# Start-up of the first projection column group: weight tiles of unit 0 loaded, split and multiplied in half-tiles, with the g_mix load moved to the scalar queue

A Trainium2 kernel in raw Bass, reviewed for correctness before it was run.

## The reference

~~~python
import math
import jax, jax.numpy as jnp
from jax import lax
import numpy as np
D_MODEL = 2048
BATCH = 1
SEQ = 256
DEPTH = 1
N_BRANCH = 4
BRANCH_W = D_MODEL // N_BRANCH
NSA_HEADS = 8
NSA_KV_GROUPS = 2
NSA_HEAD_DIM = BRANCH_W // NSA_HEADS
CMP_LEN = 32
CMP_STRIDE = 16
SLC_BLOCK = 64
SLC_TOP_N = 16
WIN = 512
Q_BLOCK = 128
S5_GROUP = 16
S5_GROUPS = BRANCH_W // S5_GROUP
S5_STATE = 64
POOL_WINDOWS = (2, 4, 8, 16)
POOL_GROUPS = len(POOL_WINDOWS)
POOL_GROUP = BRANCH_W // POOL_GROUPS
RET_HEADS = 4
RET_HEAD_DIM = BRANCH_W // RET_HEADS
RET_CHUNK = 128
D_FF = 4 * D_MODEL
PLE_DIM = 256
NORM_EPS = 1e-6
NEG_INF = -1e30
FORCE_BONUS = 1e4
NSA_Q_COLS = NSA_HEADS * NSA_HEAD_DIM
NSA_KV_COLS = 6 * NSA_KV_GROUPS * NSA_HEAD_DIM
NSA_GATE_COLS = 3 * NSA_HEADS
SPLIT_SIZES = (NSA_Q_COLS, NSA_KV_COLS, NSA_GATE_COLS, BRANCH_W, BRANCH_W,
               BRANCH_W, BRANCH_W, BRANCH_W, BRANCH_W, N_BRANCH * D_MODEL)
IN_COLS = sum(SPLIT_SIZES)
kernel_name = "hybrid_nsa_s5_pool_retention_block"
def rms_norm(x, g):
    x32 = x.astype(jnp.float32)
    y = x32 * lax.rsqrt(jnp.mean(x32 * x32, axis=-1, keepdims=True) + NORM_EPS)
    return (y * g.astype(jnp.float32)).astype(x.dtype)
def masked_softmax(s, mask, axis):
    s = jnp.where(mask, s, NEG_INF)
    e = jnp.exp(s - jnp.max(s, axis=axis, keepdims=True)) * mask
    return e / jnp.maximum(jnp.sum(e, axis=axis, keepdims=True), 1e-30)
def nsa_mixer(q, kv, gates, w_cmp_k, w_cmp_v):
    B, S, _ = q.shape
    H, G, dh = NSA_HEADS, NSA_KV_GROUPS, NSA_HEAD_DIM
    R = H // G
    f32 = jnp.float32
    q = q.reshape(B, S, G, R, dh)
    kv6 = kv.reshape(B, S, 6, G, dh)
    k_cmp, v_cmp, k_slc, v_slc, k_win, v_win = [kv6[:, :, i] for i in range(6)]
    gates = jax.nn.sigmoid(gates.astype(f32)).reshape(B, S, 3, G, R)
    scale = dh ** -0.5
    n_cmp = (S - CMP_LEN) // CMP_STRIDE + 1
    blk_idx = jnp.arange(n_cmp)[:, None] * CMP_STRIDE + jnp.arange(CMP_LEN)[None, :]
    kc = jnp.einsum('bnlgd,lde->bnge', k_cmp[:, blk_idx], w_cmp_k)
    vc = jnp.einsum('bnlgd,lde->bnge', v_cmp[:, blk_idx], w_cmp_v)
    cmp_end = blk_idx[:, -1]
    n_slc = S // SLC_BLOCK
    top_n = min(SLC_TOP_N, n_slc)
    slc_start = jnp.arange(n_slc) * SLC_BLOCK
    overlap = ((blk_idx[:, 0][:, None] < slc_start[None, :] + SLC_BLOCK)
               & (cmp_end[:, None] >= slc_start[None, :])).astype(f32)
    ks_blocks = k_slc.reshape(B, n_slc, SLC_BLOCK, G, dh).transpose(0, 3, 1, 2, 4)
    vs_blocks = v_slc.reshape(B, n_slc, SLC_BLOCK, G, dh).transpose(0, 3, 1, 2, 4)
    b_ix = jnp.arange(B)[:, None, None, None]
    g_ix = jnp.arange(G)[None, :, None, None]
    k_win_p = jnp.pad(k_win, ((0, 0), (WIN, 0), (0, 0), (0, 0)))
    v_win_p = jnp.pad(v_win, ((0, 0), (WIN, 0), (0, 0), (0, 0)))
    def query_block(c):
        start = c * Q_BLOCK
        t = start + jnp.arange(Q_BLOCK)
        qb = lax.dynamic_slice_in_dim(q, start, Q_BLOCK, axis=1)
        gb = lax.dynamic_slice_in_dim(gates, start, Q_BLOCK, axis=1)
        s = jnp.einsum('bqgrd,bngd->bgrqn', qb, kc).astype(f32) * scale
        p_cmp = masked_softmax(s, cmp_end[None, :] <= t[:, None], axis=-1)
        o_cmp = jnp.einsum('bgrqn,bngd->bqgrd', p_cmp.astype(vc.dtype), vc)
        imp = jnp.einsum('bgrqn,nj->bgqj', p_cmp, overlap)
        j = jnp.arange(n_slc)
        forced = (j[None, :] == 0) | (j[None, :] == (t // SLC_BLOCK)[:, None])
        valid = slc_start[None, :] <= t[:, None]
        imp = jnp.where(valid, imp + jnp.where(forced, FORCE_BONUS, 0.0), NEG_INF)
        _, sel = lax.top_k(imp, top_n)
        ks = ks_blocks[b_ix, g_ix, sel]
        vs = vs_blocks[b_ix, g_ix, sel]
        s = jnp.einsum('bqgrd,bgqnld->bgrqnl', qb, ks).astype(f32) * scale
        key_pos = sel[..., None] * SLC_BLOCK + jnp.arange(SLC_BLOCK)
        mask = (key_pos <= t[:, None, None])[:, :, None]
        p_slc = masked_softmax(s, mask, axis=(-2, -1))
        o_slc = jnp.einsum('bgrqnl,bgqnld->bqgrd', p_slc.astype(vs.dtype), vs)
        kw = lax.dynamic_slice_in_dim(k_win_p, start, Q_BLOCK + WIN, axis=1)
        vw = lax.dynamic_slice_in_dim(v_win_p, start, Q_BLOCK + WIN, axis=1)
        pos = start - WIN + jnp.arange(Q_BLOCK + WIN)
        mask = ((pos[None, :] <= t[:, None]) & (pos[None, :] > t[:, None] - WIN)
                & (pos[None, :] >= 0))
        s = jnp.einsum('bqgrd,bkgd->bgrqk', qb, kw).astype(f32) * scale
        p_win = masked_softmax(s, mask, axis=-1)
        o_win = jnp.einsum('bgrqk,bkgd->bqgrd', p_win.astype(vw.dtype), vw)
        o = (gb[:, :, 0, :, :, None] * o_cmp + gb[:, :, 1, :, :, None] * o_slc
             + gb[:, :, 2, :, :, None] * o_win)
        return o.astype(q.dtype)
    out = lax.map(query_block, jnp.arange(S // Q_BLOCK))
    return out.transpose(1, 0, 2, 3, 4, 5).reshape(B, S, H * dh)
def _linear_recurrence(l, r):
    a_l, b_l = l
    a_r, b_r = r
    return a_l * a_r, a_r * b_l + b_r
def s5_mixer(u, a_re, a_im, log_dt, b_re, b_im, c_re, c_im, d_skip, w_glu):
    B, S, _ = u.shape
    f32 = jnp.float32
    u32 = u.astype(f32).reshape(B, S, S5_GROUPS, S5_GROUP)
    A = lax.complex(a_re.astype(f32), a_im.astype(f32))
    dt = jnp.exp(log_dt.astype(f32))[:, None]
    A_bar = jnp.exp(A * dt)
    Bm = lax.complex(b_re.astype(f32), b_im.astype(f32))
    B_bar = ((A_bar - 1.0) / A)[..., None] * Bm
    Bu = jnp.einsum('gnc,bsgc->bsgn', B_bar, u32.astype(jnp.complex64))
    a = jnp.broadcast_to(A_bar, Bu.shape)
    _, h = lax.associative_scan(_linear_recurrence, (a, Bu), axis=1)
    Cm = lax.complex(c_re.astype(f32), c_im.astype(f32))
    y = jnp.real(jnp.einsum('gcn,bsgn->bsgc', Cm, h))
    y = y + d_skip.astype(f32).reshape(S5_GROUPS, S5_GROUP) * u32
    y = jax.nn.gelu(y).reshape(B, S, BRANCH_W).astype(u.dtype)
    ga, gb = jnp.split(y @ w_glu, 2, axis=-1)
    return ga * jax.nn.sigmoid(gb)
def pool_mixer(u, w_pool, pool_scale):
    B, S, _ = u.shape
    f32 = jnp.float32
    u32 = u.astype(f32).reshape(B, S, POOL_GROUPS, POOL_GROUP)
    csum = jnp.concatenate([jnp.zeros((B, 1, POOL_GROUPS, POOL_GROUP), f32),
                            jnp.cumsum(u32, axis=1)], axis=1)
    t = jnp.arange(S)
    pooled = []
    for gi, w in enumerate(POOL_WINDOWS):
        cg = csum[:, :, gi]
        lower = jnp.concatenate([jnp.zeros((B, w - 1, POOL_GROUP), f32), cg[:, :S - w + 1]], axis=1)
        count = jnp.minimum(t + 1, w).astype(f32)[:, None]
        pooled.append((cg[:, 1:] - lower) / count)
    pooled = jnp.stack(pooled, axis=2)
    y = jnp.einsum('bsgc,gcd->bsgd', (pooled - u32).astype(u.dtype), w_pool)
    return y.reshape(B, S, BRANCH_W) * pool_scale
def _rotate_every_two(x):
    x1 = x[..., ::2]
    x2 = x[..., 1::2]
    return jnp.stack((-x2, x1), axis=-1).reshape(x.shape)
def retention_mixer(q, k, v, gate):
    B, S, _ = q.shape
    H, dh, C = RET_HEADS, RET_HEAD_DIM, RET_CHUNK
    f32 = jnp.float32
    q = q.astype(f32).reshape(B, S, H, dh)
    k = k.astype(f32).reshape(B, S, H, dh)
    v = v.astype(f32).reshape(B, S, H, dh)
    angle = jnp.repeat(1.0 / (10000.0 ** jnp.linspace(0.0, 1.0, dh // 2)), 2)
    ang = jnp.arange(S, dtype=f32)[:, None] * angle[None, :]
    sin, cos = jnp.sin(ang)[:, None, :], jnp.cos(ang)[:, None, :]
    q = q * cos + _rotate_every_two(q) * sin
    k = (k * cos + _rotate_every_two(k) * sin) * dh ** -0.5
    n_ch = S // C
    def chunks(x):
        return x.reshape(B, n_ch, C, H, dh).transpose(1, 0, 3, 2, 4)
    log_g = jnp.log(1.0 - 2.0 ** (-5.0 - jnp.arange(H, dtype=f32)))
    idx = jnp.arange(C, dtype=f32)
    rel = idx[:, None] - idx[None, :]
    decay = jnp.where(rel >= 0, jnp.exp(jnp.maximum(rel, 0.0)[None] * log_g[:, None, None]), 0.0)
    xi = jnp.exp((idx + 1.0)[None, :] * log_g[:, None])[..., None]
    zeta = jnp.exp((C - 1.0 - idx)[None, :] * log_g[:, None])[..., None]
    g_chunk = jnp.exp(C * log_g)[:, None, None]
    def step(state, inp):
        qc, kc, vc = inp
        inner = jnp.einsum('bhnm,bhme->bhne', jnp.einsum('bhnd,bhmd->bhnm', qc, kc) * decay, vc)
        cross = jnp.einsum('bhnd,bhde->bhne', qc, state) * xi
        state = state * g_chunk + jnp.einsum('bhmd,bhme->bhde', kc * zeta, vc)
        return state, inner + cross
    state0 = jnp.zeros((B, H, dh, dh), f32)
    _, y = lax.scan(step, state0, (chunks(q), chunks(k), chunks(v)))
    y = y.transpose(1, 0, 3, 2, 4).reshape(B, S, H, dh)
    y = y * lax.rsqrt(jnp.mean(y * y, axis=-1, keepdims=True) + NORM_EPS)
    return (jax.nn.silu(gate.astype(f32)) * y.reshape(B, S, H * dh)).astype(gate.dtype)
def setup_inputs(seed: int = 0) -> dict:
    key = jax.random.key(seed)
    ks = jax.random.split(key, 32)
    f32 = jnp.float32
    L = DEPTH
    def nrm(k, shape, scale):
        return jax.random.normal(k, shape, f32) * scale
    return {
        "x": nrm(ks[0], (BATCH, SEQ, D_MODEL), 1.0),
        "p": nrm(ks[1], (DEPTH, BATCH, SEQ, PLE_DIM), 1.0),
        "g_mix": 1.0 + nrm(ks[2], (L, D_MODEL), 0.1),
        "w_in": nrm(ks[3], (L, D_MODEL, IN_COLS), D_MODEL ** -0.5),
        "w_cmp_k": nrm(ks[4], (L, CMP_LEN, NSA_HEAD_DIM, NSA_HEAD_DIM), (CMP_LEN * NSA_HEAD_DIM) ** -0.5),
        "w_cmp_v": nrm(ks[5], (L, CMP_LEN, NSA_HEAD_DIM, NSA_HEAD_DIM), (CMP_LEN * NSA_HEAD_DIM) ** -0.5),
        "s5_a_re": -0.5 + nrm(ks[6], (L, S5_GROUPS, S5_STATE), 0.01),
        "s5_a_im": math.pi * jnp.arange(S5_STATE, dtype=f32)[None, None, :] + nrm(ks[7], (L, S5_GROUPS, S5_STATE), 0.01),
        "s5_log_dt": jax.random.uniform(ks[8], (L, S5_GROUPS), f32, math.log(1e-3), math.log(1e-1)),
        "s5_b_re": nrm(ks[9], (L, S5_GROUPS, S5_STATE, S5_GROUP), (2 * S5_GROUP) ** -0.5),
        "s5_b_im": nrm(ks[10], (L, S5_GROUPS, S5_STATE, S5_GROUP), (2 * S5_GROUP) ** -0.5),
        "s5_c_re": nrm(ks[11], (L, S5_GROUPS, S5_GROUP, S5_STATE), (2 * S5_STATE) ** -0.5),
        "s5_c_im": nrm(ks[12], (L, S5_GROUPS, S5_GROUP, S5_STATE), (2 * S5_STATE) ** -0.5),
        "s5_d": nrm(ks[13], (L, BRANCH_W), 1.0),
        "s5_w_glu": nrm(ks[14], (L, BRANCH_W, 2 * BRANCH_W), BRANCH_W ** -0.5),
        "pool_w": nrm(ks[15], (L, POOL_GROUPS, POOL_GROUP, POOL_GROUP), POOL_GROUP ** -0.5),
        "pool_scale": 1.0 + nrm(ks[16], (L, BRANCH_W), 0.1),
        "w_branch": nrm(ks[17], (L, N_BRANCH, BRANCH_W, D_MODEL), BRANCH_W ** -0.5),
        "w_out": nrm(ks[18], (L, D_MODEL, D_MODEL), D_MODEL ** -0.5),
        "g_mlp": 1.0 + nrm(ks[19], (L, D_MODEL), 0.1),
        "w_mlp_up": nrm(ks[20], (L, D_MODEL, D_FF), D_MODEL ** -0.5),
        "w_mlp_down": nrm(ks[21], (L, D_FF, D_MODEL), D_FF ** -0.5),
        "w_ple_gate": nrm(ks[22], (L, D_MODEL, D_MODEL), D_MODEL ** -0.5),
        "w_ple_proj": nrm(ks[23], (L, PLE_DIM, D_MODEL), PLE_DIM ** -0.5),
        "g_final": 1.0 + nrm(ks[24], (D_MODEL,), 0.1),
    }
def reference(x, p, g_mix, w_in, w_cmp_k, w_cmp_v, s5_a_re, s5_a_im, s5_log_dt, s5_b_re, s5_b_im,
              s5_c_re, s5_c_im, s5_d, s5_w_glu, pool_w, pool_scale, w_branch, w_out, g_mlp,
              w_mlp_up, w_mlp_down, w_ple_gate, w_ple_proj, g_final):
    B, S, D = x.shape
    offsets = [0]
    for size in SPLIT_SIZES:
        offsets.append(offsets[-1] + size)
    h = x
    for i in range(DEPTH):
        u = rms_norm(h, g_mix[i])
        z = u @ w_in[i]
        (z_nsa_q, z_nsa_kv, z_nsa_g, z_s5, z_pool, z_rq, z_rk, z_rv, z_rg, z_merge) = [
            z[..., offsets[j]:offsets[j + 1]] for j in range(len(SPLIT_SIZES))]
        o_nsa = nsa_mixer(z_nsa_q, z_nsa_kv, z_nsa_g, w_cmp_k[i], w_cmp_v[i])
        o_s5 = s5_mixer(z_s5, s5_a_re[i], s5_a_im[i], s5_log_dt[i], s5_b_re[i], s5_b_im[i],
                        s5_c_re[i], s5_c_im[i], s5_d[i], s5_w_glu[i])
        o_pool = pool_mixer(z_pool, pool_w[i], pool_scale[i])
        o_ret = retention_mixer(z_rq, z_rk, z_rv, z_rg)
        merge_gates = jax.nn.sigmoid(z_merge.reshape(B, S, N_BRANCH, D))
        merged = jnp.zeros_like(h)
        for j, o in enumerate((o_nsa, o_s5, o_pool, o_ret)):
            merged = merged + merge_gates[:, :, j] * (o @ w_branch[i, j])
        h = h + merged @ w_out[i]
        v = rms_norm(h, g_mlp[i])
        h = h + jnp.square(jax.nn.relu(v @ w_mlp_up[i])) @ w_mlp_down[i]
        h = h + jax.nn.sigmoid(h @ w_ple_gate[i]) * (p[i] @ w_ple_proj[i])
    return rms_norm(h, g_final)
_drawn_inputs = setup_inputs
def setup_inputs(seed=0):
    import zlib
    import numpy as np
    out = dict(_drawn_inputs(seed))
    spreads = {}
    factors = {'s5_a_re': 64.0,
     's5_a_im': 53.112,
     's5_log_dt': 53.128,
     's5_b_re': 64.0,
     's5_b_im': 64.0,
     's5_c_re': 64.0,
     's5_c_im': 64.0}
    for name, (base, spread) in spreads.items():
        noise = np.random.default_rng([zlib.crc32(name.encode()), seed]).standard_normal(out[name].shape)
        drawn = base * np.exp(spread * noise) if base else spread * noise
        out[name] = __import__('jax').numpy.asarray(drawn.astype(out[name].dtype))
    for name, factor in factors.items():
        out[name] = (out[name] * factor).astype(out[name].dtype)
    return out
~~~

## The kernel before

This version passed the check below.

Parts that the change does not touch are left out, as marked.

~~~python
import math
from contextlib import ExitStack
import numpy as np
import concourse.bass as bass
from concourse import mybir
F32 = mybir.dt.float32
F32R = mybir.dt.float32r
ALU = mybir.AluOpType
ACT = mybir.ActivationFunctionType
AX_X = mybir.AxisListType.X
P = 128
D = 2048
S = 256
TT = S // P
KT = D // P
CW = 512
TK = 2
NCH = D // CW
TPU = KT // TK
BW = D // 4
NH, NG, DH = 8, 2, 64
R = NH // NG
NCMP = (S - 32) // 16 + 1
CP = 32
RH, RD = 4, 128
SG, SN, SC = 32, 64, 16
ST = SG * SN // P
TH = P
EPS = 1e-6
NEG = -1e30
FF = 4 * D
NFG = FF // D
PD = 256
# ... lines 34 to 42 left out
ZS = RG0 + BW
NZ = -(-ZS // CW)
ZLAST = ZS - (NZ - 1) * CW
U_MG = NZ
U_GP = U_MG + 4 * NCH
U_BR = U_GP + 1
U_WO = U_BR + NCH
U_FF = U_WO + NCH
U_PG = U_FF + NFG * 2 * NCH
U_END = U_PG + NCH
TILES = U_END * TPU
T_MG = U_MG * TPU
G_MG = NZ
G_GP = G_MG + 4 * NCH
G_BR = G_GP + 2 + NCH
G_WO = G_BR + 4 * NCH
G_FF = G_WO + NCH
G_PG = G_FF + NFG * 2 * NCH
TP_RET, TP_GLU, TP_M = 0, 1, 2
TP_H = TP_M + NCH
TP_FF = TP_H + NCH
TP_P = TP_FF + NFG * NCH
X_LOADS = [(0, TPU - 1), (1, 1)]
X_SQUARES = [(0, TPU - 1), (1, 2)]
X_SCALED = 4
RING = 4
AHEAD = RING - 1
WARM = 4
LOADED = 7
A_BAND, A_POOL, A_SEL, A_QTR, A_KTR, A_CS, A_PCT = 2, 4, 6, 7, 8, 9, 13
A_HEAD = [14 + 4 * i for i in range(NH)]
A_RTR = A_HEAD[-1] + 5
A_RS = [A_RTR + 2 + i for i in range(RH)]
A_U5 = A_RS[-1] + 1
A_RQUAD = A_U5 + 2
A_S5 = [A_RQUAD + 2 + 7 * n + (11 if n >= 4 else 0) for n in range(8)]
A_END = 4 * NCH * TPU
def hybrid_layer(nc, a, out):
    ctx = ExitStack()
    with ctx:
# ... lines 83 to 100 left out
        KB = 1024
# ... lines 102 to 189 left out
        r = Region(top, mix_end - top)
        p_hi, p_lo = r(TK, S, dt=F32R), r(TK, S, dt=F32R)
        r = Region(*rd)
        scratch = r(3, TT * CW)
        prodt, merged = scratch[:, 0, :], scratch[:, 1, :]
        relu = [scratch[:, 1, :], scratch[:, 2, :]]
        junk = at(rd[0], [D])
        pp = r(TT, D)
        gates_off = r.off
        gates = r(4, TT * CW)
        glu_s, glu_o = scratch[:, 2, :], r(TT * CW)
        assert r.off <= top
        h = at(gates_off, [TT, D])
        pgate = at(rb[0], [4, TT * CW])
        g_fin = at(rc[0], [D])
        psum = [ctx.enter_context(nc.psum_tensor(f"ps{i}", [P, 2 * CW], F32)) for i in range(4)]
        acc = psum[:2]
        aux = psum[2:]
        def sem(name):
            return ctx.enter_context(nc.semaphore(name))
        raw_in = [sem(f"raw_in{i}") for i in range(RING)]
        hi_done = sem("hi_done")
        lo_done = sem("lo_done")
        tile_used = sem("tile_used")
        grp_free = sem("grp_free")
        tp_in = sem("tp_in")
        tp_hi = sem("tp_hi")
        tp_lo = sem("tp_lo")
        x_in = [sem(f"x_in{i}") for i in range(TT)]
        xt_in = [sem(f"xt_in{i}") for i in range(TPU)]
        g_in = sem("g_in")
        zeros_done = sem("zeros_done")
        x_lo = sem("x_lo")
        x_hi = sem("x_hi")
        p_in = sem("p_in")
        const_in = sem("const_in")
        pool_in = sem("pool_in")
        cmp_in = sem("cmp_in")
        mask_in = sem("mask_in")
        ret_in = sem("ret_in")
        h_in = sem("h_in")
        fin_in = sem("fin_in")
        s5_in = sem("s5_in")
        s5_b_in = [sem(f"s5_b_in{i}") for i in range(2)]
        rot_in = sem("rot_in")
        gate_out = [sem(f"gate_out{i}") for i in range(2)]
        gate_in = [sem(f"gate_in{i}") for i in range(4)]
        gate_used = sem("gate_used")
        h_done = sem("h_done")
        h_weighted = sem("h_weighted")
        last_ssq = sem("last_ssq")
        out_dve = sem("out_dve")
        out_act = sem("out_act")
        out_sem = sem("out_stored")
        ssq_done = sem("ssq_done")
        var_done = sem("var_done")
        std_done = sem("std_done")
        rstd_done = sem("rstd_done")
        pt_hi = sem("pt_hi")
        pt_lo = sem("pt_lo")
# ... lines 250 to 258 left out
        C = CW
        def cols(w, r0, c0, width=C):
            rows = slice(r0, r0 + TK * P) if isinstance(r0, int) else bass.ds(r0, TK * P)
            cs = slice(c0, c0 + width) if isinstance(c0, int) else bass.ds(c0, width)
            return w[rows, cs].rearrange("(k p) n -> p k n", p=P)
        def load_tile(sp, u, j, src, width=C):
            if not isinstance(u, int) or u * TPU + j >= RING:
                sp.wait_ge(lo_done, u * TPU + (j - RING + 1))
            s = j % RING
            sp.dma_start(raw[:, s, :].rearrange("p (k n) -> p k n", k=TK)[:, :, 0:width], src)\
                .then_inc(raw_in[s], 16)
        def split_hi(act, u, j):
            if isinstance(u, int) and u * TPU + j >= TILES:
                return
            act.wait_ge(raw_in[j % RING], u * (16 * TPU // RING) + 16 * (j // RING + 1))
            if not isinstance(u, int) or u * TPU + j >= RING:
                act.wait_ge(tile_used, u * TPU + (j - RING + 1))
            act.activation(whi[:, j % RING, :], raw[:, j % RING, :], ACT.Copy).then_inc(hi_done, 1)
        def split_lo(eng, u, j):
            if isinstance(u, int) and u * TPU + j >= TILES:
                return
            eng.wait_ge(hi_done, u * TPU + (j + 1))
            eng.tensor_tensor(wlo[:, j % RING, :], raw[:, j % RING, :], whi[:, j % RING, :].bitcast(F32),
                              ALU.subtract).then_inc(lo_done, 1)
        def products(pe, u, j, g, par, x_hi, x_lo, kt, first, last, width=C):
            if first:
                if not isinstance(g, int) or g >= 2:
                    pe.wait_ge(grp_free, 2 * g - 2)
            pe.wait_ge(lo_done, u * TPU + (j + 1))
            s = j % RING
            for k in range(TK):
                w_h = whi[:, s, k * C:k * C + width]
                w_l = wlo[:, s, k * C:k * C + width]
                for tt in range(TT):
                    o = acc[par][:, tt * C:tt * C + width]
                    xh = x_hi[:, kt + k, tt * P:(tt + 1) * P]
                    xl = x_lo[:, kt + k, tt * P:(tt + 1) * P]
                    pe.matmul(o, xh, w_h, start=first and k == 0, stop=False)
                    pe.matmul(o, xh, w_l, start=False, stop=False)
                    mm = pe.matmul(o, xl, w_h, start=False, stop=last and k == TK - 1)
            mm.then_inc(tile_used, 1)
        def group_ready(eng, u, j):
            eng.wait_ge(tile_used, u * TPU + (j + 1))
        def quad_in(pe, n, par, src):
            if not isinstance(n, int) or n >= 2:
# ... lines 304 to 308 left out
        def quad_hi(act, n, par, dst, scale=None):
            act.wait_ge(tp_in, n + 1)
            if scale is None:
                act.activation(dst.rearrange("p k t -> p (k t)"), aux[par][:, :], ACT.Copy).then_inc(tp_hi, 1)
                return
            for k in range(4):
                i = act.activation(dst[:, k, :], aux[par][:, k * S:(k + 1) * S], ACT.Copy, scale=scale[:, k:k + 1])
            i.then_inc(tp_hi, 1)
        def quad_lo(v, n, par, dst, hi, scale=None):
            v.wait_ge(tp_hi, n + 1)
            if scale is None:
                v.tensor_tensor(dst.rearrange("p k t -> p (k t)"), aux[par][:, :],
                                hi.rearrange("p k t -> p (k t)").bitcast(F32), ALU.subtract).then_inc(tp_lo, 1)
                return
            for k in range(4):
                i = v.scalar_tensor_tensor(out=dst[:, k, :], in0=aux[par][:, k * S:(k + 1) * S],
                                           scalar=scale[:, k:k + 1], in1=hi[:, k, :].bitcast(F32),
                                           op0=ALU.mult, op1=ALU.subtract)
            i.then_inc(tp_lo, 1)
        def features(x, tt, k):
            return x[:, tt, k * P:(k + 1) * P]
        def interleaved(step):
            at_tile = [0]
            def until(n):
                while at_tile[0] < min(n, A_END):
                    step(at_tile[0])
                    at_tile[0] += 1
            return until
        gate_mem = nc.dram_tensor("gate_mem", (4 * NCH, P, TT * CW), F32, kind="Internal").ap()
        block = ctx.enter_context(nc.Block())
        @block.sync
        def _(sp):
            sp.dma_start(g_mix[:, :], a["g_mix"]).then_inc(g_in, 16)
            for i in range(NZ):
                width = C if i < NZ - 1 else ZLAST
                for j in range(TPU):
                    if i == 0:
                        sp.dma_start(xt[:, TK * j:TK * (j + 1), :], cols(a["xt"], j * TK * P, 0, S))\
                            .then_inc(xt_in[j], 16)
                    load_tile(sp, i, j, cols(a["w_mix"], j * TK * P, i * C, width), width)
                    if (i, j) in X_LOADS:
                        tt = X_LOADS.index((i, j))
                        sp.dma_start(xin[:, tt, :], a["x"][tt * P:(tt + 1) * P, :]).then_inc(x_in[tt], 16)
                if i == 1:
                    sp.dma_start(s5p[:, :, :], a["s5p"]).then_inc(const_in, 16)
                    sp.dma_start(ident[:, :], a["ident"]).then_inc(const_in, 16)
                    sp.dma_start(g_mlp[:, :], a["g_mlp"]).then_inc(const_in, 16)
                    sp.dma_start(s5_d[:, :], a["s5_d"]).then_inc(const_in, 16)
                    sp.dma_start(p_raw[:, :, :], a["pt"].rearrange("(k p) t -> p k t", p=P)).then_inc(p_in, 16)
                if i == 3:
                    sp.wait_ge(x_lo, TPU)
                    sp.wait_ge(ssq_done, TT)
                    sp.dma_start(w_cmp[:, :, :], a["w_cmp"]).then_inc(cmp_in, 16)
                    sp.dma_start(cmp_sel[:, :, :], a["cmp_sel"]).then_inc(cmp_in, 16)
                    sp.dma_start(pool_s[:, :], a["pool_scale"]).then_inc(pool_in, 16)
                if i == 4:
                    sp.dma_start(band[:, :, :, :], a["band"]).then_inc(pool_in, 16)
                if i == 5:
                    sp.dma_start(w_pool[:, :, :], a["w_pool"].rearrange("g c d -> c g d")).then_inc(pool_in, 16)
            def gate_tile(t):
                i, j = t // TPU, t % TPU
                load_tile(sp, U_MG + i, j, cols(a["w_in"], j * TK * P, ZS + (i % 4) * D + (i // 4) * C))
                if j == LOADED and i:
                    gate_store(i - 1)
            def gate_store(i):
                sp.wait_ge(grp_free, 2 * (G_MG + i + 1))
                sp.dma_start(gate_mem[i], gstage[:, i % 2, :]).then_inc(gate_out[i % 2], 16)
# ... lines 376 to 387 left out
            for q in range(1, 4):
                until(A_S5[(0, 1, 3)[q - 1]] + 2)
                if q == 1:
                    sp.wait_ge(tp_lo, TP_RET + 1)
                else:
                    sp.wait_ge(sg["bu_done"], TT * (q - 1))
                sp.dma_start(s5_b[q % 2][:, :, :, :], a["s5_b"][q]).then_inc(s5_b_in[q % 2], 16)
            until(A_END)
            for j in range(TPU):
                if j < 4:
                    src = cols(a["w_glu"], (j % 2) * TK * P, (1 - j // 2) * C)
                else:
                    src = cols(a["w_pp"], 0, (j - 4) * C)
                load_tile(sp, U_GP, j, src)
            gate_store(4 * NCH - 1)
            def gate_load(n, b):
                sp.dma_start(gates[:, b, :], gate_mem[4 * n + b]).then_inc(gate_in[b], 16)
            for n in range(NCH):
                for j in range(TPU):
                    load_tile(sp, U_BR + n, j, cols(a["w_branch"], j * TK * P, n * C))
                    if n == 0 and j == 0:
                        for i in range(2):
# ... lines 410 to 416 left out
            for n in range(NCH):
                for j in range(TPU):
                    load_tile(sp, U_WO + n, j, cols(a["w_out"], j * TK * P, n * C))
                if n == 0:
                    sp.wait_ge(sg["merged_done"], NCH)
                    sp.dma_start(h[:, :, :], a["x"].rearrange("(t p) d -> p t d", p=P)).then_inc(h_in, 16)
            with sp.Fori(0, NFG) as g:
                for n in range(NCH):
                    for j in range(TPU):
                        load_tile(sp, g * (2 * NCH) + (U_FF + n), j, cols(a["w_up"], j * TK * P, g * D + n * C))
                for n in range(NCH):
                    for j in range(TPU):
                        load_tile(sp, g * (2 * NCH) + (U_FF + NCH + n), j,
                                  cols(a["w_down"], g * D + j * TK * P, n * C))
            sp.dma_start(g_fin[:, :], a["g_final"]).then_inc(fin_in, 16)
            for n in range(NCH):
                for j in range(TPU):
                    load_tile(sp, U_PG + n, j, cols(a["w_pg"], j * TK * P, n * C))
            for n in range(NCH):
                for tt in range(TT):
                    sp.wait_ge((out_dve, out_act)[tt], n + 1)
                    sp.dma_start(out[tt * P:(tt + 1) * P, n * C:(n + 1) * C], h[:, tt, n * C:(n + 1) * C])\
                        .then_inc(out_sem, 16)
            sp.wait_ge(out_sem, 16 * TT * NCH)
        @block.tensor
        def _(pe):
            pe.wait_ge(zeros_done, 1)
            for _ in range(WARM):
                pe.matmul(aux[0][:, 0:C], z[:, 0, 0:P], z[:, 0, 0:C], start=True, stop=True)
            for i in range(NZ):
                width = C if i < NZ - 1 else ZLAST
                for j in range(TPU):
                    if i == 0:
                        pe.wait_ge(x_lo, j + 1)
                    products(pe, i, j, i, i % 2, u_hi, u_lo, j * TK, j == 0, j == TPU - 1, width)
            def hidden_in(k):
                pe.wait_ge(grp_free, 2 * (G_WO + k + 1))
                quad_in(pe, TP_H + k, (TP_H + k) % 2, lambda kk, tt: features(h, tt, 4 * k + kk))
            def last_in(k):
                pe.wait_ge(grp_free, 2 * (G_PG - NCH + k + 1))
                quad_in(pe, TP_P + k, (TP_P + k) % 2, lambda kk, tt: features(h, tt, 4 * k + kk))
            def gate_tile(t):
                i, j = t // TPU, t % TPU
                products(pe, U_MG + i, j, G_MG + i, (G_MG + i) % 2, u_hi, u_lo, j * TK, j == 0, j == TPU - 1)
            until = interleaved(gate_tile)
            until(A_BAND)
            pe.wait_ge(grp_free, 2 * NZ)
            pe.wait_ge(const_in, 64)
            pe.wait_ge(pool_in, 48)
            for g in range(4):
                pe.matmul(aux[0][:, g * S:(g + 1) * S], z[:, 0, PL0 + g * P:PL0 + (g + 1) * P],
                          band[:, g, 0, :], start=True, stop=False)
                mm = pe.matmul(aux[0][:, g * S + P:(g + 1) * S], z[:, 1, PL0 + g * P:PL0 + (g + 1) * P],
                               band[:, g, 1, P:S], start=False, stop=True)
            mm.then_inc(sg["pool_band"], 1)
            for g in range(NG):
                for tt in range(TT):
                    mm = pe.transpose(aux[1][:, g * S + tt * P:g * S + (tt + 1) * P],
                                      z[:, tt, KV0 + g * P:KV0 + (g + 1) * P], ident[:, :])
            mm.then_inc(sg["cmp_tr"], 1)
            until(A_POOL)
            pe.wait_ge(sg["pool_copied"], 1)
# ... lines 479 to 503 left out
            def q_block(hd, half):
                return hd // 2 if half == hd % 2 else NH // 2 + (hd + 1) // 2
            until(A_QTR)
            pe.wait_ge(sg["pool_lo"], 1)
# ... lines 508 to 615 left out
            for hd in range(RH):
# ... lines 617 to 626 left out
                pe.matmul(aux[1][:, C + hd * P:C + (hd + 1) * P], s_[:, 2 * P:3 * P], v(1),
                          start=False, stop=True).then_inc(sg["ry_done"], 1)
            until(A_U5)
            for k in range(4):
# ... lines 631 to 673 left out
            for j in range(TPU):
                if j == 4:
                    pe.wait_ge(pt_lo, 1)
                if j < 4:
                    products(pe, U_GP, j, G_GP + j // 2, (G_GP + j // 2) % 2, y_hi, y_lo, (j % 2) * TK,
                             j % 2 == 0, j % 2 == 1)
                else:
                    products(pe, U_GP, j, G_GP + j - 2, (G_GP + j - 2) % 2, p_hi, p_lo, 0, True, True)
                if j == 6:
                    pe.wait_ge(sg["glu_done"], 1)
                    quad_in(pe, TP_GLU, 1, lambda k, tt: glu_o[:, tt * C + k * P:tt * C + (k + 1) * P])
            def merged_in(n):
                pe.wait_ge(sg["merged_done"], n + 1)
                quad_in(pe, TP_M + n, n % 2, lambda k, tt: merged[:, tt * C + k * P:tt * C + (k + 1) * P])
            for n in range(NCH):
                for j in range(TPU):
                    g = G_BR + 4 * n + j // 2
                    if n == 0 and j == 2:
                        pe.wait_ge(tp_lo, TP_GLU + 1)
                    products(pe, U_BR + n, j, g, g % 2, o_hi, o_lo, j * TK, j % 2 == 0, j % 2 == 1)
                    if j == 1 and n:
                        merged_in(n - 1)
            for n in range(NCH):
                for j in range(TPU):
                    g = G_WO + n
                    if n == 0 and j in (0, TPU - 2):
                        pe.wait_ge(tp_lo, TP_M + (NCH if j else NCH - 1))
                    products(pe, U_WO + n, j, g, g % 2, m_hi, m_lo, j * TK, j == 0, j == TPU - 1)
                    if n == 0 and j == 1:
                        merged_in(NCH - 1)
                    if j == 3 and n:
                        hidden_in(n - 1)
            def mlp_group(g, first, final):
                for n in range(2 * NCH):
                    up = n < NCH
                    for j in range(TPU):
                        if first and n == 0 and j in (0, TPU - 2):
                            pe.wait_ge(tp_lo, TP_H + (NCH if j else NCH - 1))
                        if n == NCH and j in (0, TPU - 2):
                            pe.wait_ge(tp_lo, g * NCH + (TP_FF + (NCH if j else NCH - 1)))
                        products(pe, g * (2 * NCH) + (U_FF + n), j, g * (2 * NCH) + (G_FF + n), (G_FF + n) % 2,
                                 v_hi if up else f_hi, v_lo if up else f_lo, j * TK, j == 0, j == TPU - 1)
                        if first and n == 0 and j == 3:
                            hidden_in(NCH - 1)
                        if j == 3 and 1 <= n <= NCH:
                            pe.wait_ge(sg["sq_done"], g * NCH + n)
                            rl = relu[(n - 1) % 2]
                            quad_in(pe, g * NCH + (TP_FF + n - 1), (TP_FF + n - 1) % 2,
                                    lambda k, tt: rl[:, tt * C + k * P:tt * C + (k + 1) * P])
                        if final and j == 3 and n > NCH:
                            last_in(n - NCH - 1)
            mlp_group(0, True, False)
            with pe.Fori(1, NFG - 1) as g:
                mlp_group(g, False, False)
            mlp_group(NFG - 1, False, True)
            for n in range(NCH):
                for j in range(TPU):
                    g = G_PG + n
                    if n == 0 and j in (0, TPU - 2):
                        pe.wait_ge(tp_lo, TP_P + (NCH if j else NCH - 1))
                    products(pe, U_PG + n, j, g, g % 2, v_hi, v_lo, j * TK, j == 0, j == TPU - 1)
                    if n == 0 and j == 3:
                        last_in(NCH - 1)
        @block.scalar
        def _(act):
            act.wait_ge(zeros_done, 1)
            act.activation(rstd[:, 0, 0:1], z[:, 0, 0:1], ACT.Copy)
            act.wait_ge(g_in, 16)
            def x_high(j):
                act.wait_ge(xt_in[j], 16)
                for k in range(TK * j, TK * (j + 1)):
                    i = act.activation(u_hi[:, k, :], xt[:, k, :], ACT.Copy, scale=g_mix[:, k:k + 1])
                i.then_inc(x_hi, 1)
            def leave(i):
                group_ready(act, i, TPU - 1)
                width = C if i < NZ - 1 else ZLAST
                act.activation(z[:, 0, i * C:i * C + width], acc[i % 2][:, 0:width], ACT.Copy,
                               scale=rstd[:, 0, 0:1]).then_inc(grp_free, 1)
            for j in range(TPU):
                x_high(j)
                split_hi(act, 0, j)
            for i in range(NZ):
                for j in range(TPU):
                    if (i, j) in X_SQUARES:
                        tt = X_SQUARES.index((i, j))
                        act.wait_ge(x_in[tt], 16)
                        act.activation(xsq[:, tt, :], xin[:, tt, :], ACT.Square, accum_out=ssq[:, 0, tt:tt + 1])\
                            .then_inc(ssq_done, 1)
                    if (i, j) == (1, X_SCALED):
                        act.wait_ge(var_done, 1)
                        act.activation(rstd[:, 0, :], ssq[:, 0, :], ACT.Sqrt).then_inc(std_done, 1)
                        act.wait_ge(rstd_done, 1)
                        leave(0)
                    if i or j + AHEAD >= TPU:
                        split_hi(act, i, j + AHEAD)
                if i:
                    leave(i)
                if i == 2:
                    act.wait_ge(const_in, 64)
                    act.activation(small[:, 0, :], s5p[:, 2, :], ACT.Exp).then_inc(sg["s5_dt"], 1)
                if i == 3:
                    act.wait_ge(sg["s5_arg"], 1)
                    act.activation(small[:, 2, :], small[:, 1, :], ACT.Exp).then_inc(sg["s5_exp"], 1)
                if i == 4:
                    act.wait_ge(sg["s5_th"], 1)
                    act.activation(small[:, 8, :], small[:, 6, :], ACT.Sin).then_inc(sg["s5_sin"], 1)
                    act.activation(small[:, 9, :], small[:, 7, :], ACT.Sin).then_inc(sg["s5_sin"], 1)
            def gate_tile(t):
                i, j = t // TPU, t % TPU
                split_hi(act, U_MG + i, j + AHEAD)
                if j == TPU - 1:
                    group_ready(act, U_MG + i, j)
                    if i >= 2:
                        act.wait_ge(gate_out[i % 2], 16 * (i // 2))
                    for tt in range(TT):
                        act.activation(gstage[:, i % 2, tt * C:(tt + 1) * C],
                                       acc[(G_MG + i) % 2][:, tt * C:(tt + 1) * C],
                                       ACT.Sigmoid, scale=rstd[:, 0, tt:tt + 1]).then_inc(grp_free, 1)
            until = interleaved(gate_tile)
            until(A_BAND)
            act.wait_ge(sg["pool_band"], 1)
            act.activation(pool_t[:, :, :].rearrange("p g t -> p (g t)"), aux[0][:, :], ACT.Copy)\
                .then_inc(sg["pool_copied"], 1)
            until(A_POOL)
            act.wait_ge(sg["pool_mixed"], 1)
            for g in range(4):
                act.activation(o_hi[:, 8 + g, :], aux[0][:, g * S:(g + 1) * S], ACT.Copy, scale=pool_s[:, g:g + 1])\
                    .then_inc(sg["pool_hi"], 1)
            def q_heads(half):
                act.wait_ge(sg["q_tr"], half + 1)
                if half:
                    act.activation(q_t[:, NH, :], aux[1][:, S:2 * S], ACT.Copy, scale=DH ** -0.5)
                act.activation(q_t[:, 4 * half:4 * half + 4, :].rearrange("p k t -> p (k t)"), aux[0][:, :], ACT.Copy,
                               scale=DH ** -0.5).then_inc(sg["q_sb"], 1)
            until(A_QTR)
            q_heads(0)
            until(A_KTR)
            act.wait_ge(sg["k_tr"], 1)
            act.activation(k_t[:, :, :].rearrange("p k t -> p (k t)"), aux[1][:, C:2 * C], ACT.Copy).then_inc(sg["k_sb"], 1)
            q_heads(1)
            act.activation(ngate[:, :, :], z[:, :, NG0:NG0 + 3 * NH], ACT.Sigmoid).then_inc(sg["ngate_done"], 1)
# ... lines 815 to 818 left out
            for hd in range(NH):
# ... lines 820 to 829 left out
                if hd >= 2:
                    act.wait_ge(sg["pv_done"], hd // 2)
                act.activation(prob_t[:, hd % 2, 0:C], aux[1][:, 0:C], ACT.Copy).then_inc(sg["pt_sb"], 1)
                act.activation(prob_t[:, hd % 2, C:6 * P].rearrange("p (i k) -> p i k", i=2),
                               aux[0][:, :].rearrange("p (i k) -> p i k", i=2)[:, :, 3 * P:4 * P], ACT.Copy)\
# ... lines 835 to 843 left out
            act.wait_ge(sg["rq_tr"], 1)
            act.activation(rq_t[:, :, :].rearrange("p k t -> p (k t)"), aux[0][:, :], ACT.Copy).then_inc(sg["rq_sb"], 1)
            act.wait_ge(sg["rk_tr"], 1)
            act.activation(rk_t[:, :, :].rearrange("p k t -> p (k t)"), aux[1][:, :], ACT.Copy).then_inc(sg["rk_sb"], 1)
            until(A_RTR + 1)
            act.activation(rgate[:, :, :], z[:, :, RG0:RG0 + BW], ACT.Silu).then_inc(sg["rgate_done"], 1)
# ... lines 850 to 863 left out
            act.wait_ge(sg["u5_tr"], 1)
            act.activation(u5_t[:, :, :].rearrange("p k t -> p (k t)"), aux[0][:, :], ACT.Copy).then_inc(sg["u5_sb"], 1)
            for q in range(4):
                until(A_S5[2 * q + 2] + 5 if q < 3 else A_S5[7] + 9)
                act.wait_ge(sg["y5_done"], q + 1)
                act.activation(y5[:, :], y5[:, :], ACT.Gelu_apprx_tanh).then_inc(sg["y5_gelu"], 1)
                act.wait_ge(sg["y5_gelu"], q + 1)
                act.activation(y_hi[:, q, :], y5[:, :], ACT.Copy).then_inc(sg["y5_hi"], 1)
            act.wait_ge(p_in, 16)
            act.wait_ge(sg["bu_done"], 4 * TT)
            act.activation(p_hi[:, :, :], p_raw[:, :, :], ACT.Copy).then_inc(pt_hi, 1)
            until(A_END)
            for j in range(TPU):
                split_hi(act, U_GP, j + AHEAD)
                if j == 1:
                    group_ready(act, U_GP, 1)
                    act.activation(glu_s, acc[G_GP % 2][:, :], ACT.Sigmoid).then_inc(grp_free, 2)
            quad_hi(act, TP_GLU, 1, o_hi[:, 4:8, :])
            def merged_hi(n):
# ... lines 883 to 951 left out
            for n in range(NCH):
                hc = h[:, 1, n * C:(n + 1) * C]
                act.activation(hc, hc, ACT.Copy, scale=rstd[:, 2, 1:2]).then_inc(out_act, 1)
        @block.gpsimd
        def _(gp):
            gp.memset(z[:, 0, 0:C], 0.0).then_inc(zeros_done, 1)
        @block.vector
        def _(v):
# ... lines 960 to 971 left out
            def s5_angles():
# ... lines 973 to 981 left out
                src = 3
                for part in (p1, p2, p3):
                    link(v.scalar_tensor_tensor(out=sm(5), in0=sm(4), scalar=-part, in1=sm(src), op0=ALU.mult, op1=ALU.add))
                    src = 5
                top = float(np.nextafter(np.float32(math.pi), np.float32(0)))
# ... lines 987 to 1000 left out
            def s5_coefficients():
# ... lines 1002 to 1006 left out
                link(v.tensor_tensor(sm(13), sm(10), s5p[:, 1, :], ALU.mult))
                link(v.tensor_tensor(sm(12), sm(12), sm(13), ALU.subtract))
                link(v.tensor_tensor(sm(16), sm(12), sm(14), ALU.mult))
                link(v.tensor_copy(sm(20), sm(9)))
                link(v.tensor_copy(sm(21), sm(8)))
            def s5_power(k):
                c0, s0, c1, s1 = (20 + 2 * k + i for i in range(4))
                link(v.tensor_tensor(sm(12), sm(c0), sm(c0), ALU.mult))
                link(v.tensor_tensor(sm(13), sm(s0), sm(s0), ALU.mult))
                link(v.tensor_tensor(sm(c1), sm(12), sm(13), ALU.subtract))
                link(v.tensor_tensor(sm(12), sm(c0), sm(s0), ALU.mult))
                link(v.tensor_scalar(sm(s1), sm(12), 2.0, None, ALU.mult))
            def s5_double(half, k, parts=("cos", "sin")):
                c, s_ = rot_c[half], rot_s[half]
                n = 2 ** k
                pw = lambda i: small[:, i, 8 * half:8 * half + 8].rearrange("p (i o) -> p i o", o=1)\
                    .to_broadcast([P, 8, n])
                ck, sk = pw(20 + 2 * k), pw(21 + 2 * k)
                a_, b_ = s5_tmp[:, 0, :, 0:n], s5_tmp[:, 1, :, 0:n]
                if half:
                    a_, b_ = (t[:, :, :].rearrange("p i (o t) -> p (i o) t", o=2)[:, :, 0:n] for t in (t1, t2))
                if k == 0:
                    link(v.memset(c[:, :, 0:1], 1.0))
                    link(v.memset(s_[:, :, 0:1], 0.0))
                if "cos" in parts:
                    link(v.tensor_tensor(a_, c[:, :, 0:n], ck, ALU.mult))
                    link(v.tensor_tensor(b_, s_[:, :, 0:n], sk, ALU.mult))
                    link(v.tensor_tensor(c[:, :, n:2 * n], a_, b_, ALU.subtract))
                if "sin" in parts:
                    link(v.tensor_tensor(a_, c[:, :, 0:n], sk, ALU.mult))
                    link(v.tensor_tensor(b_, s_[:, :, 0:n], ck, ALU.mult))
                    link(v.tensor_tensor(s_[:, :, n:2 * n], a_, b_, ALU.add))
            def leave(i):
                group_ready(v, i, TPU - 1)
                width = C if i < NZ - 1 else ZLAST
                v.tensor_scalar(z[:, 1, i * C:i * C + width], acc[i % 2][:, C:C + width], rstd[:, 0, 1:2], None,
                                ALU.mult).then_inc(grp_free, 1)
            for j in range(TPU):
                v.wait_ge(x_hi, j + 1)
                for k in range(TK * j, TK * (j + 1)):
                    i = v.scalar_tensor_tensor(out=u_lo[:, k, :], in0=xt[:, k, :], scalar=g_mix[:, k:k + 1],
                                               in1=u_hi[:, k, :].bitcast(F32), op0=ALU.mult, op1=ALU.subtract)
                i.then_inc(x_lo, 1)
                split_lo(v, 0, j)
            for i in range(NZ):
                for j in range(TPU):
                    if (i, j) == (1, X_SCALED - 1):
                        mean_square(0)
                    if (i, j) == (1, X_SCALED):
                        inverse(0)
                        v.wait_ge(rstd_done, 1)
                        leave(0)
                    if i * TPU + j + AHEAD >= TPU:
                        split_lo(v, i, j + AHEAD)
                    if i == 5 and j == 1:
                        s5_numerator()
                    if i == 5 and j == 4:
                        s5_coefficients()
                    if i == 6 and j < 6:
                        s5_power(j)
                    if i == 6 and j >= 6:
                        s5_double(0, j - 6)
                    if i == 7 and j < 3:
                        s5_double(0, j + 2)
                    if i == 7 and 3 <= j < 7:
                        s5_double(0, 5 + (j - 3) // 2, ("sin", "cos")[j % 2])
                if i:
                    leave(i)
                if i == 2:
                    s5_angles()
            def gate_tile(t):
                split_lo(v, U_MG + t // TPU, t % TPU + AHEAD)
            until = interleaved(gate_tile)
            until(A_BAND)
# ... lines 1081 to 1085 left out
            for g in range(4):
                i = v.scalar_tensor_tensor(out=o_lo[:, 8 + g, :], in0=aux[0][:, g * S:(g + 1) * S],
                                           scalar=pool_s[:, g:g + 1], in1=o_hi[:, 8 + g, :].bitcast(F32),
                                           op0=ALU.mult, op1=ALU.subtract)
            i.then_inc(sg["pool_lo"], 1)
            v.wait_ge(sg["cmp_sum"], 1)
# ... lines 1092 to 1100 left out
            for rr in range(R):
                rows = slice(rr * CP, (rr + 1) * CP)
                v.tensor_copy(xg[rows, 2 * rr:2 * rr + 2, :].rearrange("p g e -> p (g e)"), aux[1][rows, 0:NG * DH])
            v.tensor_copy(kc_t[:, :, :].rearrange("p g n -> p (g n)"), aux[1][:, P:P + NG * CP]).then_inc(sg["xg_sb"], 1)
# ... lines 1105 to 1114 left out
            for tt in range(TT):
                i = v.tensor_tensor(pc[:, tt, :, :], pc[:, tt, :, :],
                                    cstat[:, 0, tt, :].rearrange("p (h o) -> p h o", o=1).to_broadcast([P, NH, CP]),
                                    ALU.subtract)
                link(i)
            v.sem_inc(sg["cs_sub"], 1)
# ... lines 1121 to 1295 left out
            v.wait_ge(pt_hi, 1)
            v.tensor_tensor(p_lo[:, :, :], p_raw[:, :, :], p_hi[:, :, :].bitcast(F32), ALU.subtract).then_inc(pt_lo, 1)
            until(A_END)
            for j in range(TPU):
# ... lines 1300 to 1446 left out
def kernel(x, p, g_mix, w_in, w_cmp_k, w_cmp_v, s5_a_re, s5_a_im, s5_log_dt, s5_b_re, s5_b_im,
# ... lines 1448 to 1493 left out
    aps = {k[3:]: nc.dram_tensor(k, v.shape, mybir.dt.from_np(v.dtype), kind="ExternalInput").ap()
           for k, v in arrays.items()}
    out = nc.dram_tensor("out", (S, D), F32, kind="ExternalOutput").ap()
# ... lines 1497 to 1500 left out
~~~

## The change

The change shortens the start of the kernel by letting the first column group work on 128-row halves of each weight tile. Each half has its own DMA, its own high and low split, and its own matmuls, with `first_in`, `first_hi` and `first_lo` tracking the first half and the existing semaphores tracking the second. The tensor engine issues the high product as soon as the high parts exist, then the two correction products, rather than waiting for everything. The `g_mix` load moves to the scalar queue so that it does not sit ahead of the first `xt` and weight loads.

~~~diff
--- before.py
+++ after.py
@@ -218,8 +218,11 @@
         x_in = [sem(f"x_in{i}") for i in range(TT)]
         xt_in = [sem(f"xt_in{i}") for i in range(TPU)]
         g_in = sem("g_in")
         zeros_done = sem("zeros_done")
+        first_in = sem("first_in")
+        first_hi = sem("first_hi")
+        first_lo = sem("first_lo")
         x_lo = sem("x_lo")
         x_hi = sem("x_hi")
         p_in = sem("p_in")
         const_in = sem("const_in")
@@ -337,16 +340,24 @@
         gate_mem = nc.dram_tensor("gate_mem", (4 * NCH, P, TT * CW), F32, kind="Internal").ap()
         block = ctx.enter_context(nc.Block())
         @block.sync
         def _(sp):
-            sp.dma_start(g_mix[:, :], a["g_mix"]).then_inc(g_in, 16)
+            def first_tile(j):
+                if j >= RING:
+                    sp.wait_ge(lo_done, j - RING + 1)
+                for k in range(TK):
+                    row = (j * TK + k) * P
+                    sp.dma_start(raw[:, j % RING, k * C:(k + 1) * C], a["w_mix"][row:row + P, 0:C])\
+                        .then_inc(raw_in[j % RING] if k else first_in, 16)
             for i in range(NZ):
                 width = C if i < NZ - 1 else ZLAST
                 for j in range(TPU):
                     if i == 0:
                         sp.dma_start(xt[:, TK * j:TK * (j + 1), :], cols(a["xt"], j * TK * P, 0, S))\
                             .then_inc(xt_in[j], 16)
-                    load_tile(sp, i, j, cols(a["w_mix"], j * TK * P, i * C, width), width)
+                        first_tile(j)
+                    else:
+                        load_tile(sp, i, j, cols(a["w_mix"], j * TK * P, i * C, width), width)
                     if (i, j) in X_LOADS:
                         tt = X_LOADS.index((i, j))
                         sp.dma_start(xin[:, tt, :], a["x"][tt * P:(tt + 1) * P, :]).then_inc(x_in[tt], 16)
                 if i == 1:
@@ -442,14 +453,33 @@
         def _(pe):
             pe.wait_ge(zeros_done, 1)
             for _ in range(WARM):
                 pe.matmul(aux[0][:, 0:C], z[:, 0, 0:P], z[:, 0, 0:C], start=True, stop=True)
+            def first_products(j):
+                s = j % RING
+                for k in range(TK):
+                    w_h, w_l = whi[:, s, k * C:(k + 1) * C], wlo[:, s, k * C:(k + 1) * C]
+                    xh = lambda tt: u_hi[:, j * TK + k, tt * P:(tt + 1) * P]
+                    xl = lambda tt: u_lo[:, j * TK + k, tt * P:(tt + 1) * P]
+                    o = lambda tt: acc[0][:, tt * C:(tt + 1) * C]
+                    pe.wait_ge(x_hi, j + 1)
+                    pe.wait_ge(hi_done if k else first_hi, j + 1)
+                    for tt in range(TT):
+                        pe.matmul(o(tt), xh(tt), w_h, start=j == 0 and k == 0, stop=False)
+                    pe.wait_ge(x_lo, j + 1)
+                    for tt in range(TT):
+                        pe.matmul(o(tt), xl(tt), w_h, start=False, stop=False)
+                    pe.wait_ge(lo_done if k else first_lo, j + 1)
+                    for tt in range(TT):
+                        mm = pe.matmul(o(tt), xh(tt), w_l, start=False, stop=j == TPU - 1 and k == TK - 1)
+                mm.then_inc(tile_used, 1)
             for i in range(NZ):
                 width = C if i < NZ - 1 else ZLAST
                 for j in range(TPU):
                     if i == 0:
-                        pe.wait_ge(x_lo, j + 1)
-                    products(pe, i, j, i, i % 2, u_hi, u_lo, j * TK, j == 0, j == TPU - 1, width)
+                        first_products(j)
+                    else:
+                        products(pe, i, j, i, i % 2, u_hi, u_lo, j * TK, j == 0, j == TPU - 1, width)
             def hidden_in(k):
                 pe.wait_ge(grp_free, 2 * (G_WO + k + 1))
                 quad_in(pe, TP_H + k, (TP_H + k) % 2, lambda kk, tt: features(h, tt, 4 * k + kk))
             def last_in(k):
@@ -735,11 +765,22 @@
                     if n == 0 and j == 3:
                         last_in(NCH - 1)
         @block.scalar
         def _(act):
+            act.dma_start(g_mix[:, :], a["g_mix"]).then_inc(g_in, 16)
             act.wait_ge(zeros_done, 1)
             act.activation(rstd[:, 0, 0:1], z[:, 0, 0:1], ACT.Copy)
             act.wait_ge(g_in, 16)
+            def first_split(j):
+                for k in range(TK):
+                    if k == 0:
+                        act.wait_ge(first_in, 16 * (j + 1))
+                    else:
+                        act.wait_ge(raw_in[j % RING], 16 * (j // RING + 1))
+                    if j >= RING and k == 0:
+                        act.wait_ge(tile_used, j - RING + 1)
+                    act.activation(whi[:, j % RING, k * C:(k + 1) * C], raw[:, j % RING, k * C:(k + 1) * C], ACT.Copy)\
+                        .then_inc(hi_done if k else first_hi, 1)
             def x_high(j):
                 act.wait_ge(xt_in[j], 16)
                 for k in range(TK * j, TK * (j + 1)):
                     i = act.activation(u_hi[:, k, :], xt[:, k, :], ACT.Copy, scale=g_mix[:, k:k + 1])
@@ -750,9 +791,9 @@
                 act.activation(z[:, 0, i * C:i * C + width], acc[i % 2][:, 0:width], ACT.Copy,
                                scale=rstd[:, 0, 0:1]).then_inc(grp_free, 1)
             for j in range(TPU):
                 x_high(j)
-                split_hi(act, 0, j)
+                first_split(j)
             for i in range(NZ):
                 for j in range(TPU):
                     if (i, j) in X_SQUARES:
                         tt = X_SQUARES.index((i, j))
@@ -1046,9 +1087,13 @@
                 for k in range(TK * j, TK * (j + 1)):
                     i = v.scalar_tensor_tensor(out=u_lo[:, k, :], in0=xt[:, k, :], scalar=g_mix[:, k:k + 1],
                                                in1=u_hi[:, k, :].bitcast(F32), op0=ALU.mult, op1=ALU.subtract)
                 i.then_inc(x_lo, 1)
-                split_lo(v, 0, j)
+                for k in range(TK):
+                    v.wait_ge(hi_done if k else first_hi, j + 1)
+                    part = slice(k * C, (k + 1) * C)
+                    v.tensor_tensor(wlo[:, j % RING, part], raw[:, j % RING, part], whi[:, j % RING, part].bitcast(F32),
+                                    ALU.subtract).then_inc(lo_done if k else first_lo, 1)
             for i in range(NZ):
                 for j in range(TPU):
                     if (i, j) == (1, X_SCALED - 1):
                         mean_square(0)
~~~

## The check

The check is the build for the chip, then a run in the instruction-level simulator with its race detector on. The run must end, and the outputs must be finite and agree with the reference within bounds. The ways it can end:

A. it passes
B. a data race: two accesses to the same memory (SBUF, PSUM or DRAM) that nothing orders, a PSUM bank conflict among them
C. a semaphore race: a wait that different increments can meet, or an increment or clear that is not ordered with a wait and can change what the wait sees
D. deadlock or hang: instructions wait on each other for ever, whether the build finds the cycle, the simulator stops, or the run times out
E. NaN or inf turns up in an output or on the way
F. wrong values: finite, but they differ from the reference by more than the check allows
G. a read of memory that was never written or still holds another tile's data, or an access out of bounds
H. the build refuses the kernel: no space, an operand or instruction that the hardware rules do not allow, or a check of the builder such as low-precision accumulation
I. the chip stops the program with an error

## The review, before the run

**DMA completion on `first_in` (highest risk).** Each tile now has two DMAs, signalled by `.then_inc(raw_in[j % RING] if k else first_in, 16)`. The k=1 half keeps a semaphore per ring slot. The k=0 half of all eight tiles uses the single semaphore `first_in`.

- `first_tile(j)` waits only `if j >= RING`, so the k=0 loads of tiles 0 to 3 are issued with nothing between them. `first_in` can then receive up to 64.
- The reader is `act.wait_ge(first_in, 16 * (j + 1))`. For j=0 it wants 16. Tile 1's load alone can supply 16, or four loads can supply partial counts.
- Tile j+4 is issued only after `lo_done >= j + 1`. When the scalar engine waits for tile j, loads up to j+3 may therefore be outstanding. The waits for j=0 to 6 are all ambiguous; only j=7, wanting all 128, is exact.
- Sharing the SP queue does not help. The Trainium skill's DMA page says completion is not FIFO per issuing engine, and that two in-flight DMAs sharing a semaphore can satisfy a wait before the earlier one has landed.
- If that wait passes early, `act.activation(whi[...], raw[...])` reads bytes tile j's DMA has not delivered. The vector engine's subtract reads the same half, ordered only through `first_hi`.

The visible old code avoids this pattern. `xt_in` has one semaphore per load, `x_in` one per load, and `raw_in` one per slot. `const_in` and `pool_in` are shared but awaited at full totals of 64 and 48.

**`raw_in`.** Unit 0 still adds 16 per tile, so 32 per slot, matching `u * (16 * TPU // RING)` in later units. Tile j+4 on a slot is issued after `lo_done >= j + 1`, which follows the scalar wait for tile j. Safe.

**`raw` reuse.** `lo_done` is incremented by the k=1 subtract, after the k=0 subtract on the same engine. The k=1 subtract follows both scalar copies. Safe apart from `first_in`.

**`whi` and `wlo` reuse.** The scalar engine waits `tile_used >= j - 3` before its k=0 write. The vector write waits for `first_hi`, which follows that wait. `tile_used` rises on the last matmul of the tile. Safe.

**Compute counters.** `hi_done`, `lo_done` and `tile_used` still rise once per tile, eight in unit 0. `first_hi` and `first_lo` each rise eight times on one engine. Formulas for unit 1 onwards still match.

**TensorE operands.** The high product waits on `x_hi` and `first_hi`/`hi_done`; the `xl` product adds `x_lo`; the `w_l` product adds `first_lo`/`lo_done`. Each operand is covered. Later units rely on the PE having already waited for all eight `x_lo`.

**PSUM.** The `tt` halves of `acc[0]` occupy separate 2 KiB banks. Each gets one start at j=0, k=0 and a stop on its last `w_l` product. The product set is unchanged and only the order differs, so numerics are fine. Evacuation waits for `tile_used` 8.

**Deadlock.** Tile 4 on the scalar engine needs `tile_used >= 1`. That depends only on tile 0 work queued earlier on every engine. SP needs `lo_done >= 1`, likewise earlier. No cycle.

**`g_mix` on the ACT queue.** It is a plain load awaited through `g_in` at 16 before the first `x_high`. VectorE uses it only after `x_hi`. Safe.

**Shapes.** Each half is [128, 512] in both source and destination, and unit 0 has full width C. The lambdas capture j and k but are called in the same iteration. Three more semaphores are unlikely to exhaust the 256 on the core, of which some are reserved.

The place deserving least trust is the shared `first_in` with its stepped wait. It is a semaphore race first; the unsafe read of `raw` is its consequence.

A 9%, B 9%, C 77%, D 1%, E 0.5%, F 1%, G 1%, H 1%, I 0.5%.

Forecast: C.

## The result

The version failed with a semaphore race.

~~~text
SemaphoreRace: Activation (I-8982) waits for semaphore $123 first_in >= 16, which can be met by SP (I-140) (incremented it to 16) and also by SP (I-146) (incremented it to 48): on hardware the wait may pass after either.
~~~

## The repair

A later version passed the same check. Against the failing version:

~~~diff
--- before.py
+++ after.py
@@ -213,19 +213,19 @@
         tile_used = sem("tile_used")
         grp_free = sem("grp_free")
         tp_in = sem("tp_in")
         tp_hi = sem("tp_hi")
         tp_lo = sem("tp_lo")
         x_in = [sem(f"x_in{i}") for i in range(TT)]
         xt_in = [sem(f"xt_in{i}") for i in range(TPU)]
         g_in = sem("g_in")
         zeros_done = sem("zeros_done")
-        first_in = sem("first_in")
+        first_in = [sem(f"first_in{i}") for i in range(RING)]
         first_hi = sem("first_hi")
         first_lo = sem("first_lo")
         x_lo = sem("x_lo")
         x_hi = sem("x_hi")
         p_in = sem("p_in")
         const_in = sem("const_in")
         pool_in = sem("pool_in")
         cmp_in = sem("cmp_in")
         mask_in = sem("mask_in")
@@ -341,19 +341,19 @@
         block = ctx.enter_context(nc.Block())
         @block.sync
         def _(sp):
             def first_tile(j):
                 if j >= RING:
                     sp.wait_ge(lo_done, j - RING + 1)
                 for k in range(TK):
                     row = (j * TK + k) * P
                     sp.dma_start(raw[:, j % RING, k * C:(k + 1) * C], a["w_mix"][row:row + P, 0:C])\
-                        .then_inc(raw_in[j % RING] if k else first_in, 16)
+                        .then_inc((raw_in if k else first_in)[j % RING], 16)
             for i in range(NZ):
                 width = C if i < NZ - 1 else ZLAST
                 for j in range(TPU):
                     if i == 0:
                         sp.dma_start(xt[:, TK * j:TK * (j + 1), :], cols(a["xt"], j * TK * P, 0, S))\
                             .then_inc(xt_in[j], 16)
                         first_tile(j)
                     else:
                         load_tile(sp, i, j, cols(a["w_mix"], j * TK * P, i * C, width), width)
@@ -766,22 +766,19 @@
                         last_in(NCH - 1)
         @block.scalar
         def _(act):
             act.dma_start(g_mix[:, :], a["g_mix"]).then_inc(g_in, 16)
             act.wait_ge(zeros_done, 1)
             act.activation(rstd[:, 0, 0:1], z[:, 0, 0:1], ACT.Copy)
             act.wait_ge(g_in, 16)
             def first_split(j):
                 for k in range(TK):
-                    if k == 0:
-                        act.wait_ge(first_in, 16 * (j + 1))
-                    else:
-                        act.wait_ge(raw_in[j % RING], 16 * (j // RING + 1))
+                    act.wait_ge((raw_in if k else first_in)[j % RING], 16 * (j // RING + 1))
                     if j >= RING and k == 0:
                         act.wait_ge(tile_used, j - RING + 1)
                     act.activation(whi[:, j % RING, k * C:(k + 1) * C], raw[:, j % RING, k * C:(k + 1) * C], ACT.Copy)\
                         .then_inc(hi_done if k else first_hi, 1)
             def x_high(j):
                 act.wait_ge(xt_in[j], 16)
                 for k in range(TK * j, TK * (j + 1)):
                     i = act.activation(u_hi[:, k, :], xt[:, k, :], ACT.Copy, scale=g_mix[:, k:k + 1])
                 i.then_inc(x_hi, 1)
~~~

## Why

**The lines.** The first half of every unit-0 weight tile reports to one counter: `.then_inc(raw_in[j % RING] if k else first_in, 16)`. ScalarE reads that counter in steps: `act.wait_ge(first_in, 16 * (j + 1))`. The only throttle on SP is `if j >= RING: sp.wait_ge(lo_done, j - RING + 1)`. With `RING = 4`, tiles 0 to 3 are issued without any wait.

**The arithmetic.** For each early tile SP issues three DMAs: the `xt` load, the k=0 half and the k=1 half. The k=0 halves of tiles 0 to 3 add 16 each, so `first_in` can reach 64 before ScalarE has consumed anything. The wait for tile 0 asks for only 16, and any one of the four loads can supply that, or a mixture of partial counts.

**The message.** `first_in >= 16` is the wait for j=0. `I-140` takes the counter to 16 and `I-146` takes it to 48. If SP's instructions are numbered consecutively, six instructions are two tiles of three DMAs each, so the pair would be the k=0 halves of tiles 0 and 2. The third increment also gives 48. The message does not say why it names this load rather than tile 1's, which is equally unordered with the wait.

**The later waits.** By reading, the same holds for j=1 to 6. Tiles up to j+3, of which those up to tile 7 report to `first_in`, may be issued once `lo_done` is j, which can be true while ScalarE waits for tile j. Only j=7 asks for the full 128. The message printed shows only the first wait.

**The repair.** `first_in` becomes a list with one semaphore per ring slot. The increment becomes `.then_inc((raw_in if k else first_in)[j % RING], 16)` and the wait becomes `act.wait_ge((raw_in if k else first_in)[j % RING], 16 * (j // RING + 1))`. All three edits are needed together.

Each slot now receives two increments, from tiles s and s+4. They cannot overlap:

- Tile s+4 is issued only after `lo_done >= s + 1`.
- That increment comes from the k=1 subtract of tile s on VectorE, which waits for `hi_done`.
- ScalarE raises `hi_done` after its k=1 copy, which comes after its `first_in` wait for tile s in program order.

The 16 can come only from tile s and the 32 only after tile s+4. This is a cure: the wait now proves that the bytes it guards have landed.

**What has nothing to do with it.** The move of `g_mix` to the scalar queue, `first_products`, the half-tile subtracts on VectorE and the counters `first_hi` and `first_lo` all stay as they were in the version that passed. The k=1 path on `raw_in` already had a semaphore per slot and keeps the same wait.

**Not settled.** No run shows whether stale bytes were actually read from `raw` in the failing version. The checker objected to the wait itself.

## On a chip

It can do harm on a chip. The Trainium skill's DMA page says the up to sixteen engines that a DMA runs on finish independently, and that two in-flight DMAs sharing a semaphore can let a wait pass before the earlier data has fully landed; it reports partitions read stale in one test program on trn2. Here ScalarE, and possibly VectorE after it, could then split weights that had not arrived and give wrong sums without an error; this kernel was not run on a chip.

## The review in hindsight

The review was right in letter and cause. The deciding step was to count what may be in flight: `first_tile(j)` waits only `if j >= RING`, so `first_in` can receive up to 64 while the j=0 wait wants 16. It did not accept the common SP queue as an order between the loads, and it set the new counter beside `raw_in`, which has one semaphore per slot.

It also bounded the fault correctly. Loads up to j+3, and on `first_in` no further than tile 7, can be outstanding, so j=0 to 6 are ambiguous and j=7 is exact.

It put the unsafe read of `raw` second, as a consequence, and the tool's message is indeed about the wait. The orderings it closed as safe are the same in the version that passed, which adds six semaphores instead of three. No real flaw shows in it.

## What to carry to other kernels

When a load is cut into pieces and a new DMA semaphore is added, count how many of its DMAs can be in flight when each wait is reached. If more than one can, a wait for a part of the total does not prove that a particular one of them has landed, even when one queue issues them all. Give each in-flight slot its own semaphore and trace that the slot's next DMA is issued only after the wait for the previous one, or wait for the full total.
